# A change to a kernel

A Trainium2 kernel in raw Bass. Each change is traced through the code before it is run; then its result is given, and at the end why.

## The inputs

From the reference program:

~~~python
D_MODEL = 1024
BATCH = 1
SEQ = 256
DEPTH = 2
MIX_WIDTH = D_MODEL
GM_HEADS = 4
GM_WIDTH = MIX_WIDTH // 2
GM_HEAD_DIM = GM_WIDTH // GM_HEADS
GM_CHUNK = 128
GLA_HEADS = 4
GLA_WIDTH = MIX_WIDTH - GM_WIDTH
GLA_DV = GLA_WIDTH // GLA_HEADS
GLA_KEY_WIDTH = GLA_WIDTH // 2
GLA_DK = GLA_KEY_WIDTH // GLA_HEADS
GLA_GATE_RANK = 16
GLA_TAU = 16.0
GLA_CHUNK = 64
IN_COLS = 2 * GM_WIDTH + 2 * GLA_KEY_WIDTH + 2 * GLA_WIDTH + GLA_GATE_RANK
D_FF = 2816
N_EXPERTS = 8
TOP_K = 2
D_FF_EXPERT = 3584
N_DENSE = (DEPTH + 1) // 2
N_MOE = DEPTH // 2
LN_EPS = 1e-5
RMS_EPS = 1e-6
DEEPNORM_ALPHA = (2 * DEPTH) ** 0.25
DEEPNORM_BETA = (8 * DEPTH) ** -0.25
GRID_W = 64
HEAD_DIM = 64
A_HEADS = 8
A_KV_HEADS = 2
B_HEADS = 8
B_KV_HEADS = 2
C_HEADS = D_MODEL // HEAD_DIM
Q_BLOCK = 128
WINDOW = 128
NA_KH = 8
NA_KW = 16
MEM_TOKENS = 256
MEM_HEADS = 4
MEM_HEAD_DIM = D_MODEL // MEM_HEADS
D_FF_2 = 256 * ((8 * D_MODEL // 3 + 255) // 256)
ROPE_THETA = 10000.0
N_ODD = DEPTH // 2
def setup_inputs(seed=0):
    out = dict(first_inputs(seed))
    for name, value in second_inputs(seed + 1).items():
        if name != "x":
            out[name + "_2"] = value
    return out
def setup_inputs(seed=0):
    import zlib
    import numpy as np
    out = dict(_drawn_inputs(seed))
    spreads = {}
    factors = {'gm_ln_b': 8.0,
     'gla_ba': 4.957,
     'ab_q_gain_2': 8.0,
     'ab_k_gain_2': 8.0,
     'ab_sink_2': 8.0,
     'c_rpb_2': 8.0}
    for name, (base, spread) in spreads.items():
        noise = np.random.default_rng([zlib.crc32(name.encode()), seed]).standard_normal(out[name].shape)
        drawn = base * np.exp(spread * noise) if base else spread * noise
        out[name] = __import__('jax').numpy.asarray(drawn.astype(out[name].dtype))
    for name, factor in factors.items():
        out[name] = (out[name] * factor).astype(out[name].dtype)
    return out
~~~

## The kernel

This version passes the check below. Parts that the changes do not touch are left out, as marked.

~~~python
import numpy as np
import concourse.bass as bass
from concourse import mybir
P = 128
F32 = mybir.dt.float32
F32R = mybir.dt.float32r
ALU = mybir.AluOpType
ACT = mybir.ActivationFunctionType
AX = mybir.AxisListType
T = 256
TT = T // P
D = 1024
# ... lines 13 to 24 left out
HD = 64
# ... lines 26 to 38 left out
AHEAD = 4
CONST = {}
def build_constants():
    cols = []
    def add(name, a):
        a = np.asarray(a, np.float32).reshape(P, -1)
        start = sum(c.shape[1] for c in cols)
        CONST[name] = (start, a.shape[1])
        cols.append(a)
    eye = np.eye(P, dtype=np.float32)
    add("identity", eye)
# ... lines 50 to 65 left out
    e = np.arange(N_EXP)
    add("earlier_expert", np.tile((e[None, :] < e[:, None]).astype(np.float32).reshape(1, -1), (P, 1)))
    return np.concatenate(cols, axis=1)
CONST_ARRAY = build_constants()
class Steps:
    def __init__(self, nc, name, counted, by=1):
        self.sem = nc.alloc_semaphore(name)
        self.known = counted.get(name, {})
        self.made = {}
        self.value = 0
        self.by = by
    def step(self, *keys):
        self.value += self.by
        for key in keys:
            assert key not in self.made, key
            self.made[key] = self.value
        return self.sem, self.by
    def same(self, key, made):
        self.made[key] = self.made[made]
    def at(self, *key):
        if self.known:
            return self.sem, self.known[key]
        return self.sem, 1
class Queue:
    def __init__(self, eng):
        self.eng = eng
        self.passed = {}
    def wait_ge(self, sem, value):
        if self.passed.get(sem, 0) < value:
            self.passed[sem] = value
            self.eng.wait_ge(sem, value)
class Program:
    def __init__(self, nc, a, out, counted):
        self.nc, self.a, self.out = nc, a, out
        self.pe, self.act, self.dve = Queue(nc.tensor), Queue(nc.scalar), Queue(nc.vector)
        self.pool, self.sp = Queue(nc.gpsimd), Queue(nc.sync)
        self.all_steps = {}
        self.counted = counted
        self.t = self.steps("tensor_results")
        self.rounded = self.steps("weights_rounded")
        self.s = self.steps("scalar_results")
        self.split = self.steps("weights_split")
# ... lines 108 to 114 stand in the diff
        self.norm_g_landed = self.steps("norm_gain_landed", 16)
        self.gain_landed = self.steps("gains_landed", 16)
        self.stored = self.steps("stores", 16)
        self.place_memory()
        self.plan_slots()
    def steps(self, name, by=1):
        self.all_steps[name] = made = Steps(self.nc, name, self.counted, by)
        return made
    def place_memory(self):
        nc = self.nc
        base = (nc.sbuf_base + 31) // 32 * 32
        at = [base]
        def put(name, shape, dt=F32):
            words = int(np.prod(shape[1:]))
            offset = at[0]
            at[0] += (words * 4 + 31) // 32 * 32
            return nc.alloc_sbuf_tensor_at(name, shape, dt, offset=offset)
        def over(name, shape, dt, offset):
            return nc.alloc_sbuf_tensor_at(name, shape, dt, offset=offset)
        x_at = at[0]
        self.x_hi = put("x_hi", [P, KT, T], F32R)
        self.x_lo = put("x_lo", [P, KT, T], F32R)
        self.rows = put("x_rows", [P, TT, D])
        gain_at = at[0]
        self.gain = put("gain_bias", [P, 2, D])
        self.consts = put("consts", [P, CONST_ARRAY.shape[1]])
        self.params = put("param_rows", [P, P])
        self.cols = put("param_cols", [P, P])
        self.pickT = put("pickT", [P, TT, P], F32R)
        self.stats = put("stats", [P, TT, 2, 6])
        self.mv = put("mean_var", [P, TT, 2])
        self.rstd = put("rstd", [P, TT])
        self.minus_half = put("minus_half", [P, 32])
        small_at = at[0]
        self.small = put("small", [P, 512])
        self.place = put("slot_of_token", [P, TT, N_EXP])
        self.chosen = put("chosen", [P, TT, N_EXP])
        self.slot_gate = put("slot_gate", [P, 1])
        self.overflow = put("overflow", [P, 1], mybir.dt.int32)
        self.biggest = put("largest_count", [P, 1])
        self.sink = put("sink", [P, 8])
        self.gains = put("gains", [P, 2, HD])
# ... lines 157 to 239 left out
    def const(self, name):
        start, n = CONST[name]
        return self.consts[:, start:start + n]
    def plan_slots(self):
# ... lines 244 to 255 left out
        self.ring = Ring(self, self.landed, self.rounded, self.split)
        self.first_loads = {}
        for st, stage in enumerate(self.stages):
# ... lines 259 to 284 left out
        self.ring.place([st for st, stage in enumerate(self.stages) if stage[0] in ("gla", "ab", "c", "mem")])
    def plan_attention(self, st, blocks, wo, last_head):
        n = 2 * len(blocks)
        self.ring.square_blocks(st, [(w, c, kh) for w, c in blocks + [(wo, 0), (wo, 512)] for kh in range(2)])
# ... lines 289 to 295 left out
class Ring:
    def __init__(self, p, landed, rounded, split):
        self.p, self.landed, self.rounded, self.split = p, landed, rounded, split
        self.names, self.load, self.frees = [], {}, []
        self.slot, self.before = {}, {}
# ... lines 301 to 303 left out
    def square_blocks(self, st, blocks):
        for n, (w, col, kh) in enumerate(blocks):
            src = w[kh * 512:(kh + 1) * 512, col:col + 512].rearrange("(k p) n -> p k n", p=P)
            self.add((st, n), [("whole", src)])
# ... lines 308 to 312 left out
    def down(self, st, q, w_down, row):
        self.add((st, "down", q), [("rows", w_down[row:row + FC, 0:D].rearrange("(j p) n -> p j n", p=P))])
# ... lines 315 to 323 left out
        for k, (q, tt) in enumerate(order):
# ... lines 325 to 344 left out
    def place(self, mixers, slots=range(RING)):
# ... lines 346 to 348 left out
        for name in self.names:
            while True:
# ... lines 351 to 356 left out
                if holder is None:
                    free.append((self.slot[what], ("used", what)))
                else:
                    free.append((what, holder))
            self.slot[name], self.before[name] = free.pop(0)
        for what, holder in coming:
            assert holder is not None or what in self.slot
    def fetch(self, *names):
        p = self.p
        for name in names:
            i = self.slot[name]
            raw = p.raw[i]
            if self.before[name] is not None:
                p.sp.wait_ge(*p.t.at(*self.before[name]))
            views = {
                "whole": raw[:, :].rearrange("p (k n) -> p k n", k=4),
                "gate": raw[:, :].rearrange("p (k m n) -> p k m n", k=4, m=2)[:, :, 0, :],
                "up": raw[:, :].rearrange("p (k m n) -> p k m n", k=4, m=2)[:, :, 1, :],
                "rows": raw[:, :].rearrange("p (j n) -> p j n", j=2),
            }
            for view, src in self.load[name]:
                p.nc.sync.dma_start(views[view], src).then_inc(*self.landed[i].step((name, view)))
    def round(self, *names):
        p = self.p
        for name in names:
            i = self.slot[name]
            p.act.wait_ge(*self.landed[i].at(name, self.load[name][-1][0]))
            p.nc.scalar.activation(p.part_hi[i][:, :], p.raw[i][:, :], ACT.Copy).then_inc(*self.rounded.step((name,)))
    def subtract(self, *names):
        p = self.p
        for name in names:
            i = self.slot[name]
# ... lines 389 to 391 left out
    def ready(self, name):
        self.p.pe.wait_ge(*self.split.at(name))
        i = self.slot[name]
# ... lines 395 to 399 left out
def pe_turn_block(p, src, bank, *key):
    nc = p.nc
    for k in range(4):
        mm = nc.tensor.transpose(p.bank[bank][:, k * P:(k + 1) * P], src[:, k * P:(k + 1) * P], p.const("identity"))
    mm.then_inc(*p.t.step(key))
def pe_turn_rows(p, st, tt):
    p.pe.wait_ge(*p.v.at("rows", st, tt))
    for half in range(2):
        pe_turn_block(p, p.rows[:, tt, half * 512:(half + 1) * 512], 2 * tt + half, "rows_turned", st, 2 * tt + half)
# ... lines 409 to 415 left out
def pe_rows_block(p, st, n, tt, bank, hi, lo, name, x=False, between=None):
    pe = p.pe
    for kh in range(2):
        slot = (st, n + kh)
        w_hi, w_lo = p.ring.ready(slot)
        if x:
            pe.wait_ge(*p.v.at("x", st, 2 * tt + kh))
        mm = pe_four(p, p.bank[bank][:, :], hi, lo, kh, tt, w_hi, w_lo, kh == 0, kh == 1)
        if kh == 0:
            if tt == 1:
                mm.then_inc(*p.t.step(("used", slot)))
            if between is not None:
                between()
    if tt == 1:
        mm.then_inc(*p.t.step((name, st, n, tt), ("used", slot)))
    else:
        mm.then_inc(*p.t.step((name, st, n, tt)))
def pe_transposed(p, st, n, banks, hi, lo, name):
    for kh in range(2):
        slot = (st, n + kh)
        w_hi, w_lo = p.ring.ready(slot)
        for b in range(2):
            for m in (2 * b, 2 * b + 1):
                for k in range(4):
                    kk = kh * 4 + k
                    w = slice(k * 512 + m * P, k * 512 + (m + 1) * P)
                    mm = product(p.nc, p.bank[banks[b]][:, (m % 2) * T:(m % 2 + 1) * T], w_hi[:, w], w_lo[:, w],
                                 hi[:, kk, :], lo[:, kk, :], start=(kk == 0 and m % 2 == 0), stop=(kk == KT - 1))
        if kh == 0:
            mm.then_inc(*p.t.step(("used", slot)))
        else:
            mm.then_inc(*p.t.step((name, st, n), ("used", slot)))
def pe_out_part(p, st, n, tt, half, kh, hi, lo):
    slot = (st, n)
    w_hi, w_lo = p.ring.ready(slot)
    mm = pe_four(p, p.bank[2 * tt + half][:, :], hi, lo, kh, tt, w_hi, w_lo, kh == 0, kh == 1)
    made = []
    if tt == 1:
        made.append(("used", slot))
    if kh == 1:
        made.append(("acc", st, tt, half))
    if made:
        mm.then_inc(*p.t.step(*made))
def pe_out_projection(p, st, n, hi, lo):
    following = p.stages[st + 1][0]
    for tt in range(TT):
        for half in range(2):
            for kh in range(2):
                if tt == 1 and half == 1 and kh == 1 and following != "mem":
                    pe_turn_rows(p, st, 0)
                pe_out_part(p, st, n + 2 * half + kh, tt, half, kh, hi, lo)
        if tt == 0 and following == "mem":
# ... lines 468 to 479 stand in the diff
    mm.then_inc(*p.t.step(("columns",)))
    p.pe.wait_ge(*p.v.at("columns"))
def pe_ffn_up(p, st, k, q, tt, kh):
    slot = (st, "up", q, kh)
    w_hi, w_lo = p.ring.ready(slot)
    p.pe.wait_ge(*p.v.at("x", st, 2 * tt + kh))
    mm = pe_four(p, p.bank[4 + k % 2][:, :], p.x_hi, p.x_lo, kh, tt, w_hi, w_lo, kh == 0, kh == 1)
    made = []
    if kh == 1:
        made.append(("up", st, k))
    if tt == 1:
        made.append(("used", slot))
    if made:
        mm.then_inc(*p.t.step(*made))
def pe_ffn_turn(p, st, k):
    pe = p.pe
    pe.wait_ge(*p.v.at("h", st, k))
    if k >= 2:
        pe.wait_ge(*p.v.at("hT", st, k - 2))
    for j in range(2):
        mm = p.nc.tensor.transpose(p.bank[6 + k % 2][:, j * P:(j + 1) * P], p.h[k % 2][:, j * P:(j + 1) * P], p.const("identity"))
    mm.then_inc(*p.t.step(("h_turned", st, k)))
def pe_ffn_down(p, st, k, q, tt):
    slot = (st, "down", q)
    w_hi, w_lo = p.ring.ready(slot)
    p.pe.wait_ge(*p.v.at("hT", st, k))
    for j in range(2):
        for half in range(2):
            cols = slice(j * D + half * 512, j * D + (half + 1) * 512)
            mm = product(p.nc, p.bank[2 * tt + half][:, :], p.hT_hi[k % 2][:, j, :], p.hT_lo[k % 2][:, j, :],
                         w_hi[:, cols], w_lo[:, cols], start=(q == 0 and j == 0), stop=(q == NFF - 1 and j == 1))
    made = [("down", st, k)]
    if q == NFF - 1:
        made += [("acc", st, tt, 0), ("acc", st, tt, 1)]
    if tt == 1:
        made.append(("used", slot))
    mm.then_inc(*p.t.step(*made))
def pe_ffn(p, st):
    order = ffn_order()
    for k, (q, tt) in enumerate(order):
        if k >= 2:
            p.pe.wait_ge(*p.v.at("h", st, k - 2))
        pe_ffn_up(p, st, k, q, tt, 0)
        if k:
            pe_ffn_turn(p, st, k - 1)
        if k == 1 and st:
            pe_turn_rows(p, st - 1, 1)
        pe_ffn_up(p, st, k, q, tt, 1)
        if k:
            pe_ffn_down(p, st, k - 1, *order[k - 1])
    k = len(order) - 1
    pe_ffn_turn(p, st, k)
    if st + 1 < len(p.stages):
        pe_turn_rows(p, st, 0)
    pe_ffn_down(p, st, k, *order[k])
def pe_gla(p, st, layer):
    pe, nc, g = p.pe, p.nc, p.gla
# ... lines 537 to 543 stand in the diff
    pe.wait_ge(*p.v.at("a_parts", st))
    for k in range(KT):
        mm = product(nc, p.bank[2][0:GLA_RANK, 0:T], g["a_hi"][:, k, :], g["a_lo"][:, k, :],
                     p.x_hi[:, k, :], p.x_lo[:, k, :], start=(k == 0), stop=(k == KT - 1))
    mm.then_inc(*p.t.step(("a_low_rank", st)))
    if st == 0:
        pe_columns(p)
    pe.wait_ge(*p.v.at("a_low_rank", st))
    pe.wait_ge(*p.small_landed[st].at("gm_b"))
    for dt in range(2):
        mm = nc.tensor.matmul(p.bank[3][:, dt * T:(dt + 1) * T], g["wa2"][:, dt * P:(dt + 1) * P], p.small[0:GLA_RANK, 0:T],
                              start=True, stop=True, skip_group_check=True)
    mm.then_inc(*p.t.step(("z", st)))
    pe_transposed(p, st, 4, [0, 1], p.x_hi, p.x_lo, "qk")
    for tt in range(TT):
        pe.wait_ge(*p.s.at(("u", "vg")[tt], st, 0))
        pe_rows_block(p, st, 6, tt, 4 + tt, p.x_hi, p.x_lo, "v")
    pe.wait_ge(*p.v.at("k_for_chunk", st))
    for jt in range(TT):
        for dt in range(2):
            out = p.bank[2 * jt + dt][:, :].rearrange("p (h i) -> p h i", h=2)
            for c in range(2 * jt, NCH):
                i = slice(c * GLA_CHUNK, (c + 1) * GLA_CHUNK)
                mm = nc.tensor.matmul(out[:, :, i], g["k_for_chunk"][:, c, dt, jt * P:(jt + 1) * P], g["q_heads"][:, dt, :, i],
                                      start=True, stop=True, skip_group_check=True)
    mm.then_inc(*p.t.step(("scores", st)))
    pe.wait_ge(*p.g.at("ws_masked", st))
    pe.wait_ge(*p.s.at("u", st, 1))
    for h in range(GM_HEADS):
        mm = nc.tensor.transpose(p.bank[6][:, h * P:(h + 1) * P], g["ws"][:, h, :], p.const("identity"))
    mm.then_inc(*p.t.step(("ws_turned", st)))
    def gating():
        pe.wait_ge(*p.s.at("wsT", st))
        pe.wait_ge(*p.g.at("v_normed", st, 1))
        for tt in range(TT):
            for h in range(GM_HEADS):
                mm = nc.tensor.matmul(p.bank[tt][:, h * P:(h + 1) * P], g["wsT"][:, h, :],
                                      g["vg"][:, tt, h * P:(h + 1) * P], start=True, stop=True, skip_group_check=True)
        mm.then_inc(*p.t.step(("gating", st)))
    def turn_cat(half, banks):
        for tt in range(TT):
            pe.wait_ge(*p.v.at("cat", st, half, tt))
            src = g["silu_g"] if half else g["u"]
            pe_turn_block(p, src[:, tt, :], banks[tt], "cat_turned", st, half, tt)
    pe.wait_ge(*p.s.at("vg", st, 1))
    pe_rows_block(p, st, 8, 0, 7, p.x_hi, p.x_lo, "g")
    pe.wait_ge(*p.s.at("v", st, 1))
    pe.wait_ge(*p.g.at("scores_masked", st, 1))
    for tt in range(TT):
# ... lines 593 to 599 left out
    pe_rows_block(p, st, 8, 1, 6, p.x_hi, p.x_lo, "g")
# ... lines 601 to 629 left out
def pe_turn_p(p, st, i, prob):
# ... lines 631 to 635 left out
    for qt in range(TT):
        for kt in range(TT):
            mm = nc.tensor.transpose(p.bank[b][:, kt * T + qt * P:kt * T + (qt + 1) * P],
                                     prob[i % 3][:, qt, kt * P:(kt + 1) * P], p.const("identity"))
    mm.then_inc(*p.t.step(("p_turned", st, i)))
def pe_weigh(p, st, i, hd, pT, after):
    pe, nc = p.pe, p.nc
    b, rows, parts = hd["out"]
# ... lines 644 to 646 left out
    for j in range(parts):
        for kt in range(TT):
            mm = nc.tensor.matmul(p.bank[b][rows, j * T:(j + 1) * T], hd["v"](kt, j), pT[i % 2][:, kt, :],
# ... lines 650 to 666 left out
def pe_turn_heads(p, st, kind, tile, b):
    pe, nc = p.pe, p.nc
    for tt in range(TT):
        pe.wait_ge(*p.v.at("rotated", st, kind, tt))
    for tt in range(TT):
        mm = nc.tensor.transpose(p.bank[b][:, tt * P:(tt + 1) * P],
                                 p.ab["rot"][:, tt, 2 * tile:2 * tile + 2, :].rearrange("p h d -> p (h d)"),
                                 p.const("identity"))
    mm.then_inc(*p.t.step(("heads_turned", st, kind, tile)))
def pe_ab(p, st):
# ... lines 677 to 679 left out
    pe_rows_block(p, st, 0, 0, 4, p.x_hi, p.x_lo, "proj", x=True)
    pe_rows_block(p, st, 2, 0, 5, p.x_hi, p.x_lo, "proj", between=second_rows)
    pe_rows_block(p, st, 0, 1, 6, p.x_hi, p.x_lo, "proj", x=True)
    pe_rows_block(p, st, 2, 1, 7, p.x_hi, p.x_lo, "proj")
    pe_rows_block(p, st, 4, 0, 0, p.x_hi, p.x_lo, "proj")
    pe_rows_block(p, st, 4, 1, 1, p.x_hi, p.x_lo, "proj")
# ... lines 686 to 701 left out
def pe_c(p, st):
# ... lines 703 to 705 left out
    pe_rows_block(p, st, 0, 0, 4, p.x_hi, p.x_lo, "v_att", x=True)
    pe_rows_block(p, st, 2, 0, 5, p.x_hi, p.x_lo, "v_att", between=second_rows)
    pe_rows_block(p, st, 0, 1, 6, p.x_hi, p.x_lo, "v_att", x=True)
    pe_rows_block(p, st, 2, 1, 7, p.x_hi, p.x_lo, "v_att")
    pe_transposed(p, st, 4, [0, 1], p.x_hi, p.x_lo, "qT")
    pe_transposed(p, st, 6, [2, 3], p.x_hi, p.x_lo, "qT")
    pe.wait_ge(*p.s.at("v_att", st, 1, 0))
    pe_transposed(p, st, 8, [4, 5], p.x_hi, p.x_lo, "kT")
    pe.wait_ge(*p.s.at("v_att", st, 1, 1))
    pe_transposed(p, st, 10, [6, 7], p.x_hi, p.x_lo, "kT")
    pe_attention(p, st, c_heads(p, st), [g["p0"], g["p1"], g["p2"]], [g["pT0"], g["pT1"]], {})
    pe_out_projection(p, st, 12, g["cat_hi"], g["cat_lo"])
def pe_mem(p, st):
# ... lines 719 to 723 left out
    for tt in range(TT):
        pe.wait_ge(*p.s.at("kT", st, 0, tt))
        pe_rows_block(p, st, 4, tt, 4 + tt, p.mem_hi, p.mem_lo, "v_att")
    pe_turn_rows(p, st - 1, 1)
    for tt in range(TT):
        pe.wait_ge(*p.s.at("kT", st, 1, tt))
        pe_rows_block(p, st, 6, tt, 6 + tt, p.mem_hi, p.mem_lo, "v_att")
    for n in range(4):
        pe.wait_ge(*p.v.at("x", st, n))
    for half in range(2):
        pe_transposed(p, st, 8 + 2 * half, [2 * half, 2 * half + 1], p.x_hi, p.x_lo, "qT")
    pe_attention(p, st, mem_heads(p, st), [g["p0"], g["p1"], g["p2"]], [g["pT0"], g["pT1"]], {})
    pe_out_projection(p, st, 12, g["cat_hi"], g["cat_lo"])
def pe_router(p, st):
# ... lines 738 to 742 left out
    for k in range(KT):
        mm = product(nc, p.bank[4][0:E, 0:T], p.router_hi[:, k, :], p.router_lo[:, k, :],
                     p.x_hi[:, k, :], p.x_lo[:, k, :], start=(k == 0), stop=(k == KT - 1))
    mm.then_inc(*p.t.step(("router",)))
    pe.wait_ge(*p.v.at("logitT"))
    for tt in range(TT):
        mm = nc.tensor.transpose(p.bank[5][:, tt * P:(tt + 1) * P], p.logitT[:, tt * P:(tt + 1) * P], p.const("identity"))
# ... lines 750 to 767 left out
        for tt in range(TT):
# ... lines 769 to 775 left out
    for tt in range(TT):
# ... lines 777 to 779 left out
def pe_expert_up(p, st, q):
# ... lines 781 to 785 left out
    for kh in range(2):
        slot = (st, "up", q, kh)
        w_hi, w_lo = p.ring.ready(slot)
# ... lines 789 to 793 left out
        if kh == 0:
            mm.then_inc(*p.t.step(("used", slot)))
    mm.then_inc(*p.t.step(("up", q), ("used", slot)))
def pe_expert_turn(p, q):
# ... lines 798 to 806 left out
    for j in range(2):
        mm = nc.tensor.transpose(p.bank[bank][:, j * P:(j + 1) * P], p.h[q % 2][:, j * P:(j + 1) * P], p.const("identity"))
    mm.then_inc(*p.t.step(("h_turned", q)))
def pe_expert_down(p, st, q):
    pe, nc = p.pe, p.nc
    slot, par = (st, "down", q), q % 2
    e, first = q // 14, q % 14 == 0
    w_hi, w_lo = p.ring.ready(slot)
# ... lines 815 to 822 left out
    mm.then_inc(*p.t.step(("down", q), ("used", slot)))
def pe_turn_pick(p, e):
# ... lines 825 to 827 left out
    for tt in range(TT):
        mm = nc.tensor.transpose(p.bank[7][:, tt * P:(tt + 1) * P], p.pick[:, tt, 0:P].bitcast(F32), p.const("identity"))
# ... lines 830 to 833 left out
    for tt in range(TT):
# ... lines 835 to 861 left out
def act_x(p, st, tt):
    for half in range(2):
        n = 2 * tt + half
        p.act.wait_ge(*p.t.at("rows_turned", st - 1, n))
        act_high_and(p, p.x_hi[:, half * 4:half * 4 + 4, tt * P:(tt + 1) * P],
                     p.bank[n][:, :].rearrange("p (k t) -> p k t", k=4), "x_hi", st, n)
def act_ahead(p, st, i, j):
    p.ring.round(*p.first_loads[st][i:j])
# ... lines 870 to 882 left out
def act_ffn(p, st):
# ... lines 884 to 886 left out
    for k, (q, tt) in enumerate(order):
# ... lines 888 to 891 left out
        early, late = dense_splits(p, st, k)
        p.ring.round(*early)
# ... lines 894 to 902 left out
def act_gla(p, st, layer):
# ... lines 904 to 913 left out
        for tt in range(TT):
# ... lines 915 to 942 left out
    for tt in range(TT):
# ... lines 944 to 960 left out
    for tt in range(TT):
# ... lines 962 to 968 left out
    act_ahead(p, st + 1, 0, 2)
    act_x(p, st + 1, 0)
    act_ahead(p, st + 1, 2, 4)
# ... lines 972 to 1004 left out
def act_out_projection(p, st):
    act_ahead(p, st + 1, 0, 2)
    if p.stages[st + 1][0] == "mem":
# ... lines 1008 to 1012 left out
        act_ahead(p, st + 1, 2, 4)
    else:
        act_ahead(p, st + 1, 2, 3)
        act_x(p, st + 1, 0)
        act_ahead(p, st + 1, 3, 4)
# ... lines 1018 to 1091 left out
    for tt in range(TT):
# ... lines 1093 to 1095 left out
    for tt in range(TT):
# ... lines 1097 to 1105 left out
def act_router(p, st):
# ... lines 1107 to 1113 left out
    for n in range(4):
        cols = slice(n % 2 * 512, (n % 2 + 1) * 512)
        act_high_and(p, p.n_hi[:, n // 2, cols], p.rows[:, n // 2, cols], "n_hi", n)
    alpha = p.stages[st][5]
    for n in range(4):
        x = p.rows[:, n // 2, n % 2 * 512:(n % 2 + 1) * 512]
# ... lines 1120 to 1129 left out
def act_experts(p, st, last=True):
# ... lines 1131 to 1147 left out
    for e in range(N_EXP):
# ... lines 1149 to 1155 left out
        if last and e + 1 == N_EXP:
            act_ahead(p, st + 1, 0, 1)
# ... lines 1158 to 1166 left out
def dve_x(p, st, tt):
    for half in range(2):
        n = 2 * tt + half
        at = slice(half * 4, half * 4 + 4), slice(tt * P, (tt + 1) * P)
        p.dve.wait_ge(*p.s.at("x_hi", st, n))
        dve_low(p, p.x_lo[:, at[0], at[1]], p.bank[n][:, :].rearrange("p (k t) -> p k t", k=4), p.x_hi[:, at[0], at[1]], "x", st, n)
def dve_ahead(p, st, i, j):
    p.ring.subtract(*p.first_loads[st][i:j])
def dve_sum(p, st, tt):
    dve, nc = p.dve, p.nc
    eps, alpha = p.stages[st][4:6]
    for half in range(2):
        x = p.rows[:, tt, half * 512:(half + 1) * 512]
# ... lines 1180 to 1183 left out
    for half in range(2):
# ... lines 1185 to 1188 left out
        made = nc.vector.bn_stats(p.stats[:, tt, half, :], p.rows[:, tt, half * 512:(half + 1) * 512])
# ... lines 1190 to 1195 left out
def dve_norm(p, st, tt):
    dve, nc = p.dve, p.nc
    x = p.rows[:, tt, :]
# ... lines 1199 to 1203 left out
    nc.vector.scalar_tensor_tensor(out=x, in0=x, scalar=p.rstd[:, tt:tt + 1], in1=p.gain[:, 1, :],
                                   op0=ALU.mult, op1=ALU.add).then_inc(*p.v.step(("rows", st, tt)))
# ... lines 1206 to 1208 left out
def dve_ffn(p, st):
# ... lines 1210 to 1213 left out
    for k, (q, tt) in enumerate(order):
# ... lines 1215 to 1219 left out
        early, late = dense_splits(p, st, k)
        p.ring.subtract(*early)
        if k == last - 1:
            dve_sum(p, st, 0)
        dve.wait_ge(*p.s.at("hT_hi", st, k))
        dve_low(p, p.hT_lo[k % 2][:, :, :], p.bank[6 + k % 2][:, 0:FC].rearrange("p (j t) -> p j t", j=2),
                p.hT_hi[k % 2][:, :, :], "hT", st, k)
        if k == 0 and st:
            dve_x(p, st, 1)
        if k == last - 1:
            dve_norm(p, st, 0)
        if k == last and not final:
            dve_x(p, st + 1, 0)
        p.ring.subtract(*late)
    dve_rows(p, st, 1)
def dve_gla(p, st, layer):
    dve, nc, g = p.dve, p.nc, p.gla
    slots = p.first_loads[st]
    vst = p.vstats
    rs = p.inv[:, 0:8].rearrange("p (t h) -> p t h", t=TT)
    log_a, tmp, b_cum, exp_b = g["log_a"], g["tmp_a"], g["b_cum"], g["exp_b"]
    if st:
        dve_x(p, st, 1)
    dve.wait_ge(*p.s.at("a_hi", st))
    dve_low(p, g["a_lo"][:, :, :], g["a_raw"][:, :, :], g["a_hi"][:, :, :], "a_parts", st)
    p.ring.subtract(slots[4], slots[5])
    dve.wait_ge(*p.t.at("a_low_rank", st))
    nc.vector.tensor_copy(p.small[0:GLA_RANK, 0:T], p.bank[2][0:GLA_RANK, 0:T]).then_inc(*p.v.step(("a_low_rank", st)))
    if st == 0:
        dve.wait_ge(*p.t.at("columns"))
        nc.vector.tensor_copy(p.cols[:, :], p.bank[3][:, 0:P]).then_inc(*p.v.step(("columns",)))
        dve.wait_ge(*p.v.at("columns"))
    dve.wait_ge(*p.t.at("z", st))
    for dt in range(2):
        c = 8 + 2 * layer + dt
        made = nc.vector.tensor_scalar(log_a[:, dt, :], p.bank[3][:, dt * T:(dt + 1) * T], p.cols[:, c:c + 1], None, ALU.add)
    made.then_inc(*p.v.step(("z", st)))
    dve.wait_ge(*p.s.at("abs_z", st))
    nc.vector.tensor_scalar(log_a[:, :, :], log_a[:, :, :], 0.0, None, ALU.min).then_inc(*p.v.step(("z_min", st)))
    dve.wait_ge(*p.s.at("ln_z", st))
    dve.wait_ge(*p.v.at("z_min", st))
# ... lines 1261 to 1266 stand in the diff
    span = p.spans
    dve.wait_ge(*p.v.at("b_cum", st))
    nc.vector.tensor_copy(span[:, :, 0:1], tot[:, :, 0:1])
    nc.vector.tensor_copy(span[:, :, 2:3], tot[:, :, 1:2])
    nc.vector.tensor_copy(span[:, :, 5:6], tot[:, :, 2:3]).then_inc(*p.v.step(("spans_1", st)))
    dve.wait_ge(*p.v.at("spans_1", st))
    nc.vector.tensor_tensor(span[:, :, 1:2], span[:, :, 0:1], tot[:, :, 1:2], ALU.add)
    nc.vector.tensor_tensor(span[:, :, 4:5], span[:, :, 2:3], tot[:, :, 2:3], ALU.add).then_inc(*p.v.step(("spans_2", st)))
    dve.wait_ge(*p.v.at("spans_2", st))
    nc.vector.tensor_tensor(span[:, :, 3:4], span[:, :, 1:2], tot[:, :, 2:3], ALU.add).then_inc(*p.v.step(("spans", st)))
    p.ring.subtract(slots[6])
    dve.wait_ge(*p.s.at("vg", st, 1))
    for tt in range(TT):
        for h in range(GM_HEADS):
            made = nc.vector.bn_stats(vst[:, tt, h, 0:6], g["vg"][:, tt, h * P:(h + 1) * P])
    made.then_inc(*p.v.step(("v_stats", st)))
    dve.wait_ge(*p.v.at("v_stats", st))
    for tt in range(TT):
        for h in range(GM_HEADS):
            made = nc.vector.bn_aggr(vst[:, tt, h, 6:8], vst[:, tt, h, 0:6])
    made.then_inc(*p.v.step(("v_mean_var", st)))
    dve.wait_ge(*p.v.at("v_mean_var", st))
    nc.vector.tensor_scalar(rs, vst[:, :, :, 7], LN_EPS, None, ALU.add).then_inc(*p.v.step(("v_eps_added", st)))
    dve.wait_ge(*p.s.at("exp_b", st))
    dve.wait_ge(*p.t.at("qk", st, 4))
    dve.wait_ge(*p.g.at("q_zero", st))
    for dt in range(2):
        for hh in range(2):
            part = slice(hh * HD, (hh + 1) * HD)
            nc.vector.scalar_tensor_tensor(
                out=g["q_heads"][part, dt, hh, :], in0=p.bank[0][part, dt * T:(dt + 1) * T],
                scalar=GLA_DK ** -0.5, in1=exp_b[part, dt, :], op0=ALU.mult, op1=ALU.mult)
    dve.wait_ge(*p.s.at("exp_minus_b", st))
    nc.vector.tensor_tensor(g["k_inv"][:, :, :], p.bank[1][:, :].rearrange("p (d t) -> p d t", d=2), tmp[:, :, :],
                            ALU.mult).then_inc(*p.v.step(("k_inv", st)))
    p.ring.subtract(slots[7])
    kc = g["k_for_chunk"]
    dve.wait_ge(*p.v.at("k_inv", st))
    dve.wait_ge(*p.g.at("k_zero", st))
    dve.wait_ge(*p.s.at("exp_spans", st))
    for c in range(NCH):
# ... lines 1308 to 1318 left out
    for tt in range(TT):
# ... lines 1320 to 1326 left out
    for tt in range(TT):
# ... lines 1328 to 1333 left out
        for tt in range(TT):
# ... lines 1335 to 1346 left out
        for tt in range(TT):
# ... lines 1348 to 1362 left out
def dve_out_projection(p, st):
    dve_ahead(p, st + 1, 0, 2)
    if p.stages[st + 1][0] == "mem":
# ... lines 1366 to 1372 left out
        dve_ahead(p, st + 1, 2, 4)
    else:
        dve_rows(p, st, 0)
        dve_ahead(p, st + 1, 2, 3)
        dve_x(p, st + 1, 0)
        dve_ahead(p, st + 1, 3, 4)
    dve_rows(p, st, 1)
def dve_attention(p, st, heads, scale, prob, cat_hi, cat_lo, meanwhile):
    dve, nc = p.dve, p.nc
    n = len(heads)
    for i in range(n + 4):
        if i < n:
# ... lines 1385 to 1392 left out
            else:
# ... lines 1394 to 1397 left out
                for qt in range(TT):
                    bias = hd["bias"](qt)
                    rows = lambda ap: ap.rearrange("p (m w) -> p m w", w=bias.shape[2])
                    made = nc.vector.scalar_tensor_tensor(
                        out=rows(P_[:, qt, :]), in0=rows(p.bank[b][:, qt * T:(qt + 1) * T]), scalar=scale,
# ... lines 1403 to 1516 left out
def dve_router(p, st):
# ... lines 1518 to 1538 left out
    for tt in range(TT):
# ... lines 1540 to 1567 left out
    for tt in range(TT):
# ... lines 1569 to 1575 left out
    for n in range(4):
        tt, half = divmod(n, 2)
        cols = slice(half * 512, (half + 1) * 512)
        dve.wait_ge(*p.s.at("n_hi", n))
        dve_low(p, p.n_lo[:, tt, cols], p.rows[:, tt, cols], p.n_hi[:, tt, cols], "n_lo", n)
# ... lines 1581 to 1598 left out
    for tt in range(TT):
# ... lines 1600 to 1611 left out
def dve_experts(p, st, last=True):
    dve, nc = p.dve, p.nc
    def chunk(q, after=None):
# ... lines 1615 to 1631 left out
    def add(e):
        for tt in range(TT):
            for half in range(2):
                part = p.rows[:, tt, half * 512:(half + 1) * 512]
# ... lines 1636 to 1643 left out
    for e in range(N_EXP):
# ... lines 1645 to 1648 left out
        if last and e + 1 == N_EXP:
            dve_ahead(p, st + 1, 0, 1)
# ... lines 1651 to 1657 left out
def pool_load(p, landed, name, dst, src):
    p.nc.gpsimd.dma_start(dst, src).then_inc(*landed.step((name,)))
# ... lines 1660 to 1670 left out
def pool_gain(p, st):
    pool, (gain, bias) = p.pool, p.stages[st][2:4]
    if st:
        pool.wait_ge(*p.v.at("rows", st - 1, 1))
# ... lines 1675 to 1703 left out
    for tt in range(TT):
        nc.gpsimd.tensor_tensor(g["vg"][:, tt, :], g["vg"][:, tt, :], g["gm_g"][:, :], ALU.mult).then_inc(
            *p.g.step(("v_gained", st, tt)))
        pool.wait_ge(*p.g.at("v_gained", st, tt))
        nc.gpsimd.tensor_tensor(g["vg"][:, tt, :], g["vg"][:, tt, :], g["gm_b"][:, :], ALU.add).then_inc(
            *p.g.step(("v_normed", st, tt)))
    for jt in range(TT):
        sT = g["scoresT"][:, jt, :, jt * P:(jt + 1) * P]
        pool.wait_ge(*p.s.at("scores", st, jt, 1))
        nc.gpsimd.affine_select(out=sT, in_=sT, compare_op=ALU.is_ge, fill=0.0, base=0,
                                pattern=[[0, GLA_HEADS], [1, P]], channel_multiplier=-1).then_inc(
            *p.g.step(("scores_masked", st, jt)))
    pool.wait_ge(*p.t.at("ws_turned", st))
    pool_load(p, p.norm_g_landed, st, g["norm_g"][:, :], a["gla_norm_g"][layer].partition_broadcast(P))
    pool.wait_ge(*p.norm_g_landed.at(st))
    for tt in range(TT):
        if tt:
            pool.wait_ge(*p.v.at("o_mean_square", st))
            pool_power(p, p.inv[:, 0:8], p.minus_half[:, 0:8], "o_rstd", st)
        pool.wait_ge(*p.s.at("silu_g", st, tt))
        nc.gpsimd.tensor_tensor(g["silu_g"][:, tt, :], g["silu_g"][:, tt, :], g["norm_g"][:, :], ALU.mult).then_inc(
            *p.g.step(("gate_gained", st, tt)))
def pool_router(p, st):
    pool, nc = p.pool, p.nc
    pool.wait_ge(*p.t.at("cat_turned", st - 1, 1, 1))
    pool_load(p, p.small_landed[st], "router", p.router_raw[:, :, :], p.a["router_w"][0].rearrange("(k p) e -> p k e", p=P))
    nc.gpsimd.memset(p.logitT[:, :], 0.0).then_inc(*p.g.step(("logitT_zero",)))
    nc.gpsimd.memset(p.before_me[:, :, :], 1.0).then_inc(*p.g.step(("before_me_ones",)))
    pool.wait_ge(*p.g.at("before_me_ones"))
    strict = p.before_me[:, 0, :]
    nc.gpsimd.affine_select(out=strict, in_=strict, compare_op=ALU.is_gt, fill=0.0, base=0, pattern=[[1, P]],
                            channel_multiplier=-1).then_inc(*p.g.step(("before_me",)))
def pool_ab(p, st):
    pool, nc = p.pool, p.nc
    def rotate(kind, tt):
        cos, sin, x1, x2, (s0, s1, s2) = ab_rotation(p, kind, tt)
        if kind:
            pool.wait_ge(*p.s.at("proj", st, 2, tt))
            pool.wait_ge(*p.v.at("rotated", st, 0, tt))
        else:
            pool.wait_ge(*p.v.at("rms_gained", st, tt))
        nc.gpsimd.tensor_tensor(s2, x2, cos, ALU.mult).then_inc(*p.g.step(("x2_cos", st, kind, tt)))
# ... lines 1746 to 1751 stand in the diff
        rotate(0, tt)
    for tt in range(TT):
        rotate(1, tt)
def pool_c(p, st):
    pool, nc, bias = p.pool, p.nc, p.qkv["bias"]
    rpb = p.a["c_rpb_2"]
    n_dr, n_dc = 2 * NA_KH - 1, 2 * NA_KW - 1
    for ro in range(2):
        for h in range(C_HEADS):
            off = h * n_dr * n_dc + (NA_KH - 1 - 2 - ro) * n_dc + NA_KW - GRID_W
            src = bass.AP(rpb.tensor, off, [[1, GRID_W], [n_dc, BIAS_ROWS], [1, GRID_W]])
            pool_load(p, p.small_landed[st], ("bias", ro, h), bias[ro * GRID_W:(ro + 1) * GRID_W, h, :, :], src)
    pool.wait_ge(*p.small_landed[st].at(("bias", 1, C_HEADS - 1)))
    for h in range(C_HEADS):
        nc.gpsimd.tensor_tensor(bias[:, h, :, :], bias[:, h, :, :],
                                p.const("neighbours").unsqueeze(1).to_broadcast([P, BIAS_ROWS, GRID_W]), ALU.add).then_inc(
            *p.g.step(("bias", st, h)))
def pool_mem(p, st):
    last = MIX_LAST[p.stages[st - 1][0]]
    p.pool.wait_ge(*p.t.at("weighed", st - 1, last))
    pool_load(p, p.small_landed[st], "mem", p.mem_row[:, :, :], p.a["mem_2"][0].rearrange("(t p) d -> p t d", p=P))
MIX_LAST = {"ab": 15, "c": 15, "mem": 3}
def ab_heads(p, st):
    g = p.ab
    window = p.const("window").rearrange("p (q k) -> p q k", q=TT)
    heads = []
    for kind in range(2):
        for h in range(8):
            rows = slice((h % 2) * HD, (h % 2 + 1) * HD)
            kv, tile = h // 4, kind * 4 + h // 2
            at = kind * 768 + 640 + kv * HD
            heads.append(dict(
                terms=[(g["qT"][rows, tile, :], g["kT"][rows, kind * 2 + kv, :])],
                v=lambda kt, j, at=at: g["proj"][:, kt, at:at + HD],
                bias=(lambda qt: window[:, qt, :].unsqueeze(1)) if kind else None, bias_ready=None,
                sink=p.sink[:, h:h + 1] if kind else None,
                out=(tile % 2, rows, 1), flush=(tile, 1) if h % 2 else None,
                ready=[("heads_turned", st, kind, 3 if kind else 5)]))
    return heads
def c_heads(p, st):
    g = p.qkv
    heads = []
    for h in range(C_HEADS):
        rows = slice((h % 2) * HD, (h % 2 + 1) * HD)
        heads.append(dict(
            terms=[(g["qT"][rows, h // 2, :], g["kT"][rows, h // 2, :])],
            v=lambda kt, j, h=h: g["v_att"][:, kt, h * HD:(h + 1) * HD],
            bias=lambda qt, h=h: g["bias"][:, h, 2 - 2 * qt:2 - 2 * qt + ROWS, ::-1],
            bias_ready=("bias", st, h), sink=None, out=((h // 2) % 2, rows, 1),
# ... lines 1801 to 1812 left out
    for st in stages:
        kind, which = p.stages[st][:2]
# ... lines 1815 to 1825 left out
    for st in stages:
        kind, which = p.stages[st][:2]
# ... lines 1828 to 1838 left out
    for st in stages:
        kind, which = p.stages[st][:2]
# ... lines 1841 to 1851 left out
    for st in stages:
        kind, which = p.stages[st][:2]
# ... lines 1854 to 1870 left out
def sync_store(p, st):
    sp, nc = p.sp, p.nc
    for tt in range(TT):
        sp.wait_ge(*p.v.at("rows", st, tt))
        for half in range(2):
            cols = slice(half * 512, (half + 1) * 512)
            nc.sync.dma_start(p.out[0, tt * P:(tt + 1) * P, cols], p.rows[:, tt, cols]).then_inc(*p.stored.step((tt, half)))
    sp.wait_ge(*p.stored.at(1, 1))
def experts_again(p, st):
# ... lines 1880 to 1887 left out
    t, s, v = (p.steps(f"{n}_results_again") for n in ("tensor", "scalar", "vector"))
    again = Ring(p, [p.steps(f"slot{i}_landed_again", 16) for i in range(RING)], p.steps("weights_rounded_again"),
                 p.steps("weights_split_again"))
    again.expert_chunks(st)
    again.place([])
    back = Ring(p, [p.steps(f"slot{i}_landed_back", 16) for i in range(RING)], p.steps("weights_rounded_back"),
                p.steps("weights_split_back"))
    for name in names[:RING]:
        back.load[name], back.slot[name], back.before[name] = p.ring.load[name], p.ring.slot[name], None
    with nc.If(more > 0):
        for q in queues:
            q.wait_ge(*p.v.at("placed"))
            q.wait_ge(*p.s.at("total", 3))
            q.wait_ge(*p.ring.split.at(names[AHEAD - 1]))
            for name in names[:RING]:
                q.wait_ge(*p.landed[p.ring.slot[name]].at(name, p.ring.load[name][-1][0]))
        p.t, p.s, p.v, p.ring = t, s, v, again
        nc.vector.tensor_scalar(p.place[:, :, :], p.place[:, :, :], float(P), None, ALU.subtract).then_inc(*p.v.step(("moved",)))
        p.dve.wait_ge(*p.v.at("moved"))
        again.fetch(*again.names)
        again.round(*names[:AHEAD])
        again.subtract(*names[:AHEAD])
        pe_experts(p, st)
        act_experts(p, st, last=False)
        dve_experts(p, st, last=False)
        for q in queues:
            q.wait_ge(*p.v.at("added", N_EXP - 1, 1, 1))
        nc.vector.tensor_scalar(p.place[:, :, :], p.place[:, :, :], float(P), None, ALU.add).then_inc(*p.v.step(("moved_back",)))
        back.fetch(*names[:RING])
        back.round(*names[:AHEAD])
        back.subtract(*names[:AHEAD])
        for q in queues:
            q.wait_ge(*p.v.at("moved_back"))
            q.wait_ge(*back.split.at(names[AHEAD - 1]))
            for name in names[:RING]:
                q.wait_ge(*back.landed[back.slot[name]].at(name, back.load[name][-1][0]))
    p.t, p.s, p.v, p.ring = kept
    for q, was in zip(queues, passed):
        q.passed = was
def build_program(nc, args, out, counted):
    p = Program(nc, args, out, counted)
# ... lines 1929 to 1951 stand in the diff
    experts_again(p, moe)
    p.ring.fetch(*p.ring.names[early:])
    sync_store(p, len(p.stages) - 1)
    pe_experts(p, moe)
    pe_turn_rows(p, moe, 0)
    tensor_program(p, behind)
    act_experts(p, moe)
    act_ahead(p, moe + 1, 1, 2)
    act_x(p, moe + 1, 0)
    act_ahead(p, moe + 1, 2, AHEAD)
    scalar_program(p, behind)
    dve_experts(p, moe)
    dve_rows(p, moe, 0)
    dve_ahead(p, moe + 1, 1, 2)
    dve_x(p, moe + 1, 0)
    dve_ahead(p, moe + 1, 2, 3)
    dve_rows(p, moe, 1)
    dve_ahead(p, moe + 1, 3, AHEAD)
    vector_program(p, behind)
    pool_gain(p, moe)
    pool_rstd(p, moe, 0)
    pool_rstd(p, moe, 1)
    pool_gain(p, moe + 1)
    gpsimd_program(p, behind)
    return {name: made.made for name, made in p.all_steps.items()}
_INS = ["x", "w_in", "gm_ws", "gm_bs", "gm_ln_g", "gm_ln_b", "gla_wa2", "gla_ba", "gla_norm_g", "w_out", "ln_mix_g",
        "ln_mix_b", "ffn_w_gate", "ffn_w_up", "ffn_w_down", "router_w", "exp_w_gate", "exp_w_up", "exp_w_down",
        "ln_ffn_g", "ln_ffn_b", "mem_2", "ln_g_2", "ln_b_2", "ffn_w_gate_2", "ffn_w_up_2", "ffn_w_down_2",
        "ab_w_in_2", "ab_w_out_2", "ab_q_gain_2", "ab_k_gain_2", "ab_sink_2", "c_w_in_2", "c_w_out_2", "c_rpb_2",
        "mem_w_q_2", "mem_w_kv_2", "mem_w_o_2"]
def kernel(**inputs):
    import concourse.bacc as _bacc
    from concourse.bass_utils import run_bass_kernel_spmd as _run
    arrays = {}
    for name in _INS + ["consts"]:
        if name == "consts":
            a = CONST_ARRAY
        elif name == "c_rpb_2":
            a = np.ascontiguousarray(np.asarray(inputs[name])[..., ::-1])
        else:
            a = np.ascontiguousarray(inputs[name])
        arrays[f"in_{name}_dram"] = a
    counted = {}
    for _ in range(2):
        nc = _bacc.Bacc("TRN2", target_bir_lowering=False, num_devices=1)
        args = {}
        for name in _INS + ["consts"]:
            a = arrays[f"in_{name}_dram"]
            args[name] = nc.dram_tensor(f"in_{name}_dram", a.shape, mybir.dt.from_np(a.dtype), kind="ExternalInput").ap()
        out = nc.dram_tensor("out_dram", (1, T, D), F32, kind="ExternalOutput").ap()
        counted = build_program(nc, args, out, counted)
    r = _run(nc, [arrays], core_ids=[0])
    return r.results[0]["out_dram"]
~~~

## The check

Each version is built for the chip and then run in the instruction-level simulator with its race detector on. The run must end, and the outputs must be finite and agree with the reference within bounds. A version can fail by a data race, a semaphore race, a deadlock, NaN or inf, wrong values, a read of memory that it has not written, or a refusal by the build. The simulator fills memory that was never written with NaN and refuses most reads of bytes that still belong to an earlier tile.

## Change 1, to the kernel above

~~~diff
--- before.py
+++ after.py
@@ -108,7 +108,8 @@
         self.v = self.steps("vector_results")
         self.g = self.steps("gpsimd_results")
         self.landed = [self.steps(f"slot{i}_landed", 16) for i in range(RING)]
-        self.x_landed = self.steps("x_landed", 16)
+        self.x_landed = [self.steps(f"x_landed{tt}", 16) for tt in range(TT)]
+        self.identity_landed = self.steps("identity_landed", 16)
         self.const_landed = self.steps("consts_landed", 16)
         self.rows_landed = self.steps("param_rows_landed", 16)
         self.small_landed = {st: self.steps(f"small_landed{st}", 16) for st in (0, 2, 3, 6, 9, 10)}
@@ -468,12 +469,10 @@
             p.pe.wait_ge(*p.small_landed[st + 1].at("mem"))
             for b in range(4):
                 pe_turn_block(p, p.mem_row[:, b // 2, b % 2 * 512:(b % 2 + 1) * 512], 4 + b, "mem_turned", st + 1, b)
-def pe_start(p):
-    pe = p.pe
-    pe.wait_ge(*p.const_landed.at("consts"))
-    pe.wait_ge(*p.x_landed.at("x"))
-    for n in range(4):
-        pe_turn_block(p, p.rows[:, n // 2, n % 2 * 512:(n % 2 + 1) * 512], n, "rows_turned", -1, n)
+def pe_turn_x(p, tt):
+    p.pe.wait_ge(*p.x_landed[tt].at("x"))
+    for n in (2 * tt, 2 * tt + 1):
+        pe_turn_block(p, p.rows[:, tt, n % 2 * 512:(n % 2 + 1) * 512], n, "rows_turned", -1, n)
 def pe_columns(p):
     p.pe.wait_ge(*p.rows_landed.at("k_gain"))
     mm = p.nc.tensor.transpose(p.bank[3][:, 0:P], p.params[:, :], p.const("identity"))
@@ -537,7 +536,13 @@
     def second_rows():
         if st:
             pe_turn_rows(p, st - 1, 1)
-    pe_rows_block(p, st, 0, 0, 4, p.x_hi, p.x_lo, "u", x=True)
+    def second_x():
+        if st == 0:
+            pe_turn_x(p, 1)
+    if st == 0:
+        pe.wait_ge(*p.identity_landed.at("identity"))
+        pe_turn_x(p, 0)
+    pe_rows_block(p, st, 0, 0, 4, p.x_hi, p.x_lo, "u", x=True, between=second_x)
     pe_rows_block(p, st, 2, 0, 5, p.x_hi, p.x_lo, "vg", between=second_rows)
     pe_rows_block(p, st, 0, 1, 6, p.x_hi, p.x_lo, "u", x=True)
     pe_rows_block(p, st, 2, 1, 7, p.x_hi, p.x_lo, "vg")
@@ -1261,6 +1266,7 @@
     nc.vector.tensor_tensor(log_a[:, :, :], log_a[:, :, :], tmp[:, :, :], ALU.subtract).then_inc(*p.v.step(("log_a", st)))
     flat = lambda t: t[:, :, :].rearrange("p d t -> p (d t)")
     dve.wait_ge(*p.v.at("log_a", st))
+    dve.wait_ge(*p.const_landed.at("consts"))
     nc.vector.tensor_tensor_scan(flat(b_cum), p.const("scan_keep"), flat(log_a), 0.0, ALU.mult, ALU.add).then_inc(
         *p.v.step(("b_cum", st)))
     tot = b_cum[:, :, :].rearrange("p d (c j) -> p d c j", j=GLA_CHUNK)[:, :, :, GLA_CHUNK - 1]
@@ -1746,6 +1752,7 @@
         pool.wait_ge(*p.v.at("x1_cos", st, kind, tt))
         pool.wait_ge(*p.g.at("x2_cos", st, kind, tt))
         nc.gpsimd.tensor_tensor(x1, x1, sin, ALU.mult).then_inc(*p.g.step(("x1_sin", st, kind, tt)))
+    pool.wait_ge(*p.const_landed.at("consts"))
     for tt in range(TT):
         pool.wait_ge(*p.v.at("mean_square", st, tt))
         pool_power(p, p.inv[:, tt * NH:(tt + 1) * NH], p.minus_half[:, 0:NH], "head_rstd", st, tt)
@@ -1929,23 +1936,32 @@
     moe = [st for st, stage in enumerate(p.stages) if stage[0] == "moe"][0]
     before, behind = range(0, moe), range(moe + 1, len(p.stages))
     early = p.ring.names.index(p.first_loads[moe][0]) + RING
-    nc.sync.dma_start(p.rows[:, :, :], args["x"][0].rearrange("(t p) d -> p t d", p=P)).then_inc(*p.x_landed.step(("x",)))
-    nc.sync.dma_start(p.consts[:, :], args["consts"]).then_inc(*p.const_landed.step(("consts",)))
-    p.ring.fetch(*p.ring.names[:early])
-    pe_start(p)
+    names = p.ring.names
+    eye = CONST["identity"][1]
+    x = lambda tt: nc.sync.dma_start(p.rows[:, tt, :], args["x"][0, tt * P:(tt + 1) * P, :]).then_inc(*p.x_landed[tt].step(("x",)))
+    x(0)
+    nc.sync.dma_start(p.consts[:, 0:eye], args["consts"][:, 0:eye]).then_inc(*p.identity_landed.step(("identity",)))
+    p.ring.fetch(*names[:2])
+    x(1)
+    p.ring.fetch(*names[2:4])
+    nc.sync.dma_start(p.consts[:, eye:], args["consts"][:, eye:]).then_inc(*p.const_landed.step(("consts",)))
+    p.ring.fetch(*names[4:early])
     tensor_program(p, before)
     pe_router(p, moe)
     act_x(p, 0, 0)
+    act_ahead(p, 0, 0, 2)
     act_x(p, 0, 1)
-    act_ahead(p, 0, 0, AHEAD)
+    act_ahead(p, 0, 2, AHEAD)
     scalar_program(p, before)
     act_router(p, moe)
     dve_x(p, 0, 0)
+    dve_ahead(p, 0, 0, 2)
     dve_x(p, 0, 1)
-    dve_ahead(p, 0, 0, AHEAD)
+    dve_ahead(p, 0, 2, AHEAD)
     vector_program(p, before)
     dve_router(p, moe)
     pool_start(p)
+    p.pool.wait_ge(*p.landed[p.ring.slot[names[1]]].at(names[1], "whole"))
     pool_gla_loads(p, 0, 0)
     pool_gain(p, 0)
     gpsimd_program(p, before)
~~~

### Trace

1. The hunks in order.
 - (a) `x_landed` becomes a list of two semaphores, and `identity_landed` is added.
 - (b) `pe_start` becomes `pe_turn_x(p, tt)`: banks 2tt and 2tt+1, rows tt. The PE wait on `const_landed` is dropped.
 - (c) `pe_gla` at st 0 turns rows 0 first, and turns rows 1 through `between=second_x` inside block 0.
 - (d) DVE waits on `const_landed` before the scan.
 - (e) Pool waits on `const_landed` in `pool_ab`.
 - (f) `build_program` splits the x and consts DMAs, interleaves fetches, halves the ahead work on ACT and DVE, and adds a Pool wait on a slot semaphore.

2. Semaphore names and keys. `x_landed0` and `x_landed1` each get one `step(("x",))`, value 16, and `at("x")` forms the same key `("x",)`. `identity_landed` gets `("identity",)` at 16 and `const_landed` gets `("consts",)` at 16. Each has a single DMA, so a wait for 16 means all of its data landed, as the Trainium skill's page on DMA bandwidth and descriptors requires. All are made through `steps`, so the second build pass finds the values in `counted`. On the first pass `at` returns 1, which matters only for that discarded program.

3. Bytes covered. `add("identity", eye)` is the first add printed, with 128 columns. Could another constant stand before it and put the identity outside `0:eye`? `cols = []` is followed directly by the definition of `add` and then this call, so its start is 0. The DMAs cover columns 0:128 and 128:end, disjoint and complete. x goes to `rows[:, 0, :]` and `rows[:, 1, :]`, each [128, 1024] from `x[0, tt*128:(tt+1)*128, :]`, the same bytes as the old rearranged load.

4. PE at st 0. It waits identity 16, then x_landed0 16, and turns n = 0 and 1 into banks 0 and 1 with keys ("rows_turned", -1, 0) and ("rows_turned", -1, 1). Block n=0, tt=0, kh=0 waits `split` of (0,0) and x (0,0), then writes bank 4. `second_x` waits x_landed1 and turns n = 2 and 3 into banks 2 and 3. Then kh=1 waits split of (0,1) and x (0,1). The column index `n % 2 * 512` gives 0, 512, 0, 512, the same as before.

5. Is there a cycle? ACT runs act_x(0,0), which needs rows_turned 0 and 1 and has them. It then rounds the first two loads, which need only DMA. It then runs act_x(0,1), which needs rows_turned 2 and 3, hence PE past kh=0, hence split of (0,0) and x (0,0).
 - DVE runs dve_x(0,0), then `dve_ahead(p, 0, 0, 2)`, then dve_x(0,1). So split (0,0) and (0,1) come before its wait on x_hi 2.
 - With the old order, all four loads came after dve_x(0,1); that would have closed a cycle, and the new split avoids it.
 - Loads 2 and 3 then follow on both engines. PE block n=2 needs splits of (0,2) and (0,3), after turn 1 has been issued. The chain moves forward only.

6. Does the first pair of loads equal slots (0,0) and (0,1)? `square_blocks` adds (st, n) in ascending n, and block 0 uses n + kh = 0 and 1. The building of `first_loads` is left out, but `names[1]` is used with view "whole", the view that `square_blocks` gives every block. Later `dve_gla` subtracts `slots[4]` and onward in the same order, and the queue order of the rounds is unchanged: 0,1,2,3.

7. PSUM banks. PE writes banks 2 and 3, ACT and DVE read banks 0 and 1 for x tile 0, and bank 4 belongs to block 0. These are different banks, so the collision rule of the Trainium skill's PSUM page is not met. Bank 2 is next written by `a_low_rank`, and bank 3 by `pe_columns` and z. Before those, block (0, tt=1, x=True) waits x (0,2) and (0,3), which DVE steps after reading those banks. DVE's own wait on `x_hi` covers ACT's read. Banks 0 and 1 are next written by qk, behind x (0,0) and (0,1).

8. Transposes and accumulation. `second_x` falls between kh=0 and kh=1 of a group open in bank 4. A transpose clears written-bits only in the bank it writes, 2 or 3, so bank 4's partial sum stays. The PE then continues with start False at kh=1.

9. Who reads the non-identity constants with the PE wait gone? Before, everything was covered transitively by the PE wait. Now the first printed reader is the DVE scan with `scan_keep`, directly behind the new `dve.wait_ge(*p.const_landed.at("consts"))`. DVE's later reads (window bias, rotation tables, router ordering) follow on the same queue.
 - PE reads only the identity in the printed st 0 code up to z: `pe_columns` and turn blocks. Later PE work depends on DVE's steps past `b_cum`, such as `k_for_chunk`, which carries the order on.
 - Pool reads `neighbours` in `pool_c`. `pool_ab` waits on the constants itself, and the bias buffers of later stages are behind the progress of other engines. `pool_start` and ACT's possible uses are left out, so nothing is claimed of them.

10. rows readers. Do later in-place updates of rows on ACT or DVE still follow x's landing and the transposes? ACT's act_x(0,1) waits rows_turned -1,3, the last transpose, and PE had passed both x waits. Any later ACT access is behind that on its queue, and DVE passes `x_hi` of n = 3 first. Closed.

11. SP order: x(0), identity, fetch 0:2, x(1), fetch 2:4, consts, fetch 4:early. Could a fetch before consts block on `used`? `names[:RING]` are treated as the initial residents with distinct slots, and AHEAD = 4 lies within the ring, so the first four have no predecessor. Consts are issued without any PE wait, so DVE's new wait is met.

12. The Pool wait on `landed[slot of names[1]]` for 16. The slot's next DMA comes only after PE's used step for names[1], which needs its first landing, so only the first DMA can meet 16. The DMA does not depend on Pool. `pool_gla_loads` feeds a_raw and wa2, which ACT and PE need later than this point. This wait only delays them.

13. Legality: an SBUF column slice at byte 512 of consts is a plain fp32 DMA with its partitions on dim 0. The SBUF plan does not grow. The added semaphores are two.

14. Weighing: the riskiest new access is the read of `scan_keep` without PE's old wait, closed by DVE's new wait. The interleaving of turn 1 with block 0 was the likeliest deadlock, closed by the early `dve_ahead(p, 0, 0, 2)`. What remains is an unseen early constant read. The forecast is that it passes.

Verdict before the run: it passes the check (chance of passing: 88 in 100).

### Result

The version passed the check. It also gave the right result on a Trainium2 chip.

## Why change 1 passed

A near version failed with a semaphore race:

~~~text
SemaphoreRace: PE (I-336) waits for semaphore $116 consts_landed >= 16, which can be met by SP (I-173) (incremented it to 16) and also by SP (I-179) (incremented it to 32): on hardware the wait may pass after either.
~~~

From that version to this one:

~~~diff
--- before.py
+++ after.py
@@ -109,5 +109,6 @@
         self.g = self.steps("gpsimd_results")
         self.landed = [self.steps(f"slot{i}_landed", 16) for i in range(RING)]
-        self.x_landed = self.steps("x_landed", 16)
+        self.x_landed = [self.steps(f"x_landed{tt}", 16) for tt in range(TT)]
+        self.identity_landed = self.steps("identity_landed", 16)
         self.const_landed = self.steps("consts_landed", 16)
         self.rows_landed = self.steps("param_rows_landed", 16)
@@ -470,5 +471,5 @@
                 pe_turn_block(p, p.mem_row[:, b // 2, b % 2 * 512:(b % 2 + 1) * 512], 4 + b, "mem_turned", st + 1, b)
 def pe_turn_x(p, tt):
-    p.pe.wait_ge(*p.x_landed.at("x", tt))
+    p.pe.wait_ge(*p.x_landed[tt].at("x"))
     for n in (2 * tt, 2 * tt + 1):
         pe_turn_block(p, p.rows[:, tt, n % 2 * 512:(n % 2 + 1) * 512], n, "rows_turned", -1, n)
@@ -536,10 +537,11 @@
         if st:
             pe_turn_rows(p, st - 1, 1)
-        else:
+    def second_x():
+        if st == 0:
             pe_turn_x(p, 1)
     if st == 0:
-        pe.wait_ge(*p.const_landed.at("identity"))
+        pe.wait_ge(*p.identity_landed.at("identity"))
         pe_turn_x(p, 0)
-    pe_rows_block(p, st, 0, 0, 4, p.x_hi, p.x_lo, "u", x=True)
+    pe_rows_block(p, st, 0, 0, 4, p.x_hi, p.x_lo, "u", x=True, between=second_x)
     pe_rows_block(p, st, 2, 0, 5, p.x_hi, p.x_lo, "vg", between=second_rows)
     pe_rows_block(p, st, 0, 1, 6, p.x_hi, p.x_lo, "u", x=True)
@@ -1937,7 +1939,7 @@
     names = p.ring.names
     eye = CONST["identity"][1]
-    x = lambda tt: nc.sync.dma_start(p.rows[:, tt, :], args["x"][0, tt * P:(tt + 1) * P, :]).then_inc(*p.x_landed.step(("x", tt)))
+    x = lambda tt: nc.sync.dma_start(p.rows[:, tt, :], args["x"][0, tt * P:(tt + 1) * P, :]).then_inc(*p.x_landed[tt].step(("x",)))
     x(0)
-    nc.sync.dma_start(p.consts[:, 0:eye], args["consts"][:, 0:eye]).then_inc(*p.const_landed.step(("identity",)))
+    nc.sync.dma_start(p.consts[:, 0:eye], args["consts"][:, 0:eye]).then_inc(*p.identity_landed.step(("identity",)))
     p.ring.fetch(*names[:2])
     x(1)
~~~

The change cuts two loads into four DMAs: two x halves and two parts of `consts`. It could most easily have broken at the waits for them. `Steps.step` adds 16 per DMA, so two DMAs counted on one semaphore make the first worth 16 and the second 32. The message shows this: PE waits for `consts_landed >= 16`, which SP's I-173 and I-179 can both meet. The differing lines are `pe.wait_ge(*p.const_landed.at("identity"))` and the identity DMA that stepped `p.const_landed`. I-173 is likely that identity DMA and I-179 the rest of the constants.

The deciding rule comes from the message and the Trainium skill's page on DMA bandwidth and descriptors: increments of two DMAs in flight on one semaphore can mix, so 16 does not prove that the first has landed. Here `self.identity_landed = self.steps("identity_landed", 16)` gives the identity its own semaphore, and `self.x_landed = [self.steps(f"x_landed{tt}", 16) for tt in range(TT)]` does the same for each x half. Each of these three semaphores then counts one DMA, and so does `const_landed`, so a wait on any of the four can be met by one DMA alone.

The other risk was a cycle through `between=second_x`. `dve_ahead(p, 0, 0, 2)` before `dve_x(p, 0, 1)`, with its ACT counterpart, makes the weights of block 0 ready before either engine waits for the second x turn.

The trace in hindsight. The forecast was right. Step 2 decided it, by one DMA per new semaphore; step 5 closed the cycle. Step 11 is wrong in its evidence: the printed uses of `names[:RING]` are in `experts_again`, where `again.round(*names[:AHEAD])` runs on a ring that holds only the expert chunks, so they do not show which loads are the first residents of the main ring.

Steps 6, 9 and 11 rested partly on left-out lines: the building of `first_loads`, the constant uses of `pool_start` and ACT, and the placement of slots. Step 9 also took Pool's `neighbours` read as covered by the earlier wait in `pool_ab`, whose stage order is not printed. The result settles these for the simulator; the chip run gave the right result.

To carry over. When one DMA is split into several that are waited for separately, check that each wait on a partial landing has a semaphore that no DMA outside the wait's count increments, unless that increment is ordered after the wait or after the increments that the wait counts. When PE work moves between two halves of a block, check that ACT and DVE prepare that block's weights before they wait for the moved work.
